# A change to a kernel

A Trainium2 kernel in raw Bass. Each change is traced through the code before it is run; then its result is given, and at the end why.

## The inputs

From the reference program:

~~~python
D_MODEL = 1024
BATCH = 1
SEQ = 256
DEPTH = 2
GRID_W = 64
D_GROUP = 256
N_GROUPS = 4
D_MIX = N_GROUPS * D_GROUP
HEAD_DIM = 64
CONV_A_WIDTH = 31
CONV_B_WIDTH = 3
SWA_Q_HEADS = D_GROUP // HEAD_DIM
SWA_KV_HEADS = 2
SWA_WINDOW = 128
SWA_BLOCK = 128
NA_HEADS = D_GROUP // HEAD_DIM
NA_KH_MAX = 8
NA_KW = 16
ROPE_THETA = 10000.0
EPS = 1e-6
NEG_INF = -1e30
SPLIT_SIZES = (
    D_GROUP, D_GROUP, D_GROUP,
    D_GROUP, D_GROUP, D_GROUP, D_GROUP,
    SWA_Q_HEADS * HEAD_DIM, SWA_KV_HEADS * HEAD_DIM,
    SWA_KV_HEADS * HEAD_DIM, D_GROUP,
    NA_HEADS * HEAD_DIM, NA_HEADS * HEAD_DIM,
    NA_HEADS * HEAD_DIM, D_GROUP,
)
D_IN = sum(SPLIT_SIZES)
D_MIX_2 = D_MODEL
FOX_WIDTH = D_MIX_2 // 4
DIL_WIDTH = D_MIX_2 // 4
HGRN_WIDTH = D_MIX_2 // 2
FOX_HEADS = FOX_WIDTH // HEAD_DIM
DIL_HEADS = DIL_WIDTH // HEAD_DIM
HGRN_EXPAND = 128
HGRN_HEADS = HGRN_WIDTH // HGRN_EXPAND
HGRN_VDIM = HGRN_WIDTH // HGRN_HEADS
HGRN_FDIM = HGRN_HEADS * HGRN_EXPAND
def setup_inputs(seed=0):
    out = dict(first_inputs(seed))
    for name, value in second_inputs(seed + 1).items():
        if name != "x":
            out[name + "_2"] = value
    return out
def setup_inputs(seed=0):
    import zlib
    import numpy as np
    out = dict(_drawn_inputs(seed))
    spreads = {}
    factors = {'conv_a_b': 4.641,
     'ln_a_g': 3.039,
     'ln_a_b': 8.0,
     'swa_sink': 8.0,
     'na_rpb': 5.955,
     'ffn1_norm_2': 4.644,
     'mix_norm_2': 4.104,
     'hgrn_lower_bounds_2': 31.968,
     'hgrn_out_norm_2': 22.678,
     'ffn2_norm_2': 5.581,
     'final_norm_2': 8.283}
    for name, (base, spread) in spreads.items():
        noise = np.random.default_rng([zlib.crc32(name.encode()), seed]).standard_normal(out[name].shape)
        drawn = base * np.exp(spread * noise) if base else spread * noise
        out[name] = jnp.asarray(drawn.astype(out[name].dtype))
    for name, factor in factors.items():
        out[name] = (out[name] * factor).astype(out[name].dtype)
    return out
~~~

## The kernel

This version passes the check below. Parts that the changes do not touch are left out, as marked.

~~~python
from contextlib import ExitStack
import numpy as np
import concourse.bass as bass
from concourse import mybir
F32 = mybir.dt.float32
F32R = mybir.dt.float32r
I32 = mybir.dt.int32
ACT = mybir.ActivationFunctionType
ALU = mybir.AluOpType
P = 128
TOKENS = 256
D = 1024
# ... lines 13 to 18 left out
TPU = 2
NR = 5
NS = 6
WARM = 46
PHASES = (("b1", 0), ("b1", 1), ("f1", 0), ("mix", 0), ("f2", 0), ("f1", 1), ("mix", 1), ("f2", 1))
TILES = {"b1": 72, "mix": 72, "f1": 132, "f2": 132}
Y_ORDER = {"b1": (4, 5, 6, 7, 0, 1, 2, 3), "mix": (0, 1, 2, 3, 4, 5, 6, 7)}
C_HEADS = (0, 2, 1, 3)
GAIN = {("b1", 0): 0, ("b1", 1): 1, ("f1", 0): 2, ("mix", 0): 3, ("f2", 0): 4, ("f1", 1): 5,
        ("mix", 1): 6, ("f2", 1): 7}
# ... lines 29 to 44 left out
def constants():
# ... lines 46 to 68 left out
    put("negh", np.full((P, 16), -0.5))
# ... lines 70 to 73 left out
        if n < 32:
            second = np.arange(16) // n
            s = p[:, None] % 32
            msk[:, i - 2] = (s // (2 * n) == second[None]) & (s % (2 * n) < n)
    return c, np.ascontiguousarray(freq), msk.reshape(P, 5 * 16)
def turn_digits():
    pi = 314159265358979323846264338327950288419716939937510582097494459
    one = 1 << 100
    out = []
    for s in (24, 17, 10, 3, -4, -11):
        c = ((one << (s + 11)) * 10 ** 62 // (2 * pi) >> 11) % one
        if c >= one // 2:
            c -= one
        hi = (c + (1 << 83)) >> 84
        lo = c - (hi << 84)
        out.append((1.5 * 2.0 ** (23 + s), hi * 2.0 ** (-16 - s), lo * 2.0 ** (-100 - s)))
    return out, 10 ** 62 / (2 * pi), 2 * pi / 10 ** 62
UNIT = TPU * NCOL
START = tuple(sum(TILES[p] for p, _ in PHASES[:n]) for n in range(len(PHASES) + 1))
NTILES = START[-1]
NUNITS = NTILES // TPU
SPLIT_UNITS = 3
FUSED = PHASES.index(("f1", 0))
END = len(PHASES)
RBC_SLOT = {2: 0, 4: 1, 5: 0, 7: 1}
TURN_STEPS = 62
LAST_OUT = (("out", 3), ("out", "3b"))
# ... lines 101 to 106 stand in the diff
    "b1": ("sum", "gate", "cq", "ck", "dq", "dk", "sC0a", "sC0b", "sD0a", "sD0b", "tC00", "tC01", "sC1a", "sC1b",
           "tD00", "tD01", "sD1a", "sD1b", "tC10", "tC11", "tD10", "tD11", "zC", "zD", "yC", "yD", "conv", "bx", "yA", "bz"),
    "f": ("sum", "rbc"),
    "mix": ("lb", "ff", "sum", "cum", "f0", "f1", "qk0", "qk1", "qk2", "qk3", "fq0", "fq1", "fk0", "fk1", "sF0a", "sF0b",
            "m0", "tF00", "sF1a", "sF1b", "m1", "tF10", "tF11", "m2", "yF", "m3", "lq", "lk", "m4", "sL0a", "sL0b", "m5",
            "tL00", "sL1a", "sL1b", "m6", "tL10", "tL11", "m7", "yL", "o0", "o1", "g0", "g1"),
}
def bank_plan():
    plan, count, pair, turn = {}, [0] * 8, 0, 0
    def use(n, name, bank):
        plan[n, name] = bank, count[bank]
        count[bank] += 1
    for n, (kind, _) in enumerate(PHASES):
        for c in range(7 if kind in ("b1", "mix") else NFF):
            for t in range(2):
                use(n, ("in", c, t), 2 * pair + t)
            pair = 1 - pair
        for q in range(4):
            use(n, ("out", q), 2 * pair + q % 2)
            if n == END - 1 and q == 3:
                use(n, LAST_OUT[1], 2 * (1 - pair))
            if q % 2:
                pair = 1 - pair
        names = MISC[kind if kind in MISC else "f"]
        if n == FUSED:
            names = names + ("gfx",)
        for name in names:
# ... lines 134 to 146 left out
def program(nc, x_in, w_in, par_in, cst_in, lev_in, msk_in, pos_in, rpb_in, lng_in, lnb_in, out):
    ctx = ExitStack()
    def sb(name, shape, dt=F32, where=None):
        return (where or ctx).enter_context(nc.sbuf_tensor("s_" + name, shape, dt))
    def sem(name):
        return ctx.enter_context(nc.semaphore(name))
# ... lines 153 to 162 left out
    def x_block(part, n, k, tokens=slice(0, TOKENS)):
        at = TOKENS * k + (FEED_AT if k and PHASES[n][0] in ("f1", "f2") else 0)
# ... lines 165 to 188 left out
    rbc = sb("rbc", [P, 2, TOKENS])
    arena = ExitStack()
    hh = sb("hh", [P, NFT, TOKENS], F32R, arena)
    hl = sb("hl", [P, NFT, TOKENS], F32R, arena)
    gu = sb("gu", [P, 2, 2, TOKENS], F32, arena)
    sg = sb("sg", [P, 2, TOKENS], F32, arena)
    hb = sb("hb", [P, 2, TOKENS], F32, arena)
    arena.close()
    class Attention:
        def __init__(self, where, name, slots):
            self.s = sb(name + "_s", [P, 2, 4, TOKENS], F32, where)
            self.pt = sb(name + "_pt", [P, slots, 4, P], F32, where)
            self.stat = sb(name + "_stat", [P, 4, 4, 4], F32, where)
    arena = ExitStack()
    y1 = [sb(f"y1{j}", [P, 8, TOKENS], F32R, arena) for j in range(2)]
    ha = sb("ha", [P, 2, 256], F32, arena)
    hp = sb("hp", [P, 2, 286], F32, arena)
    acc = sb("acc", [P, 2, 256], F32, arena)
    an = sb("an", [P, 2, 256], F32, arena)
    az = sb("az", [P, 2, 256], F32, arena)
    ln = sb("ln", [P, 2, 256], F32, arena)
    cr1 = sb("cr1", [P, 2, 384], F32, arena)
    cr2 = sb("cr2", [P, 2, 384], F32, arena)
    cv = sb("cv", [P, 2, 128], F32, arena)
    cqt = sb("cqt", [P, 2, TOKENS], F32, arena)
    ckt = sb("ckt", [P, TOKENS], F32, arena)
    dqk = sb("dqk", [P, 2, 512], F32, arena)
# ... lines 216 to 222 stand in the diff
    bp = sb("bp", [P, 2, 258], F32, arena)
    bacc = sb("bacc", [P, 2, 256], F32, arena)
    bz = sb("bz", [P, 2, 256], F32, arena)
    cdz = sb("cdz", [P, 2, 512], F32, arena)
    bst = sb("bst", [P, 2, 6], F32, arena)
    bmv = sb("bmv", [P, 2, 2], F32, arena)
    lnr = sb("lnr", [P, 2], F32, arena)
    nsk = sb("nsk", [P, 4], F32, arena)
    at1 = Attention(arena, "at1", 8)
    arena.close()
    arena = ExitStack()
    y2 = [sb(f"y2{j}", [P, 4, TOKENS], F32R, arena) for j in range(2)]
    y2r = [sb(f"y2r{j}", [P, 4, TOKENS], F32R, arena) for j in range(2)]
    fd = sb("fd", [P, 4, TOKENS], F32, arena)
    span = sb("span", [P, 4 * TOKENS], F32, arena)
    fg = sb("fg", [P, 2, 512], F32, arena)
    kk = sb("kk", [P, 2, 512], F32, arena)
    qq = sb("qq", [P, 2, 512], F32, arena)
    hv = qq
    ho = sb("ho", [P, 2, 512], F32, arena)
    qkt = sb("qkt", [P, 2, 4, TOKENS], F32, arena)
    am = sb("am", [P, 4, 2, P], F32, arena)
    near = sb("near", [P, 8, 32], F32, arena)
    ax = sb("ax", [P, 4, P], F32, arena)
    dj = sb("dj", [P, P], mybir.dt.bfloat16, arena)
    dia = sb("dia", [P, 2, 4], F32, arena)
    hs = sb("hs", [P, 2, 4], F32, arena)
    fqk = sb("fqk", [P, 2, 2, 4, 66], F32, arena)
    vv = sb("vv", [P, 2, 512], F32, arena)
    fqt = sb("fqt", [P, 4, TOKENS], F32, arena)
    fkt = sb("fkt", [P, 4, TOKENS], F32, arena)
    fz = sb("fz", [P, 4, 2, 4], F32, arena)
    rt = kk[:, 0, :].rearrange("p (n h i) -> p n h i", n=4, i=8)
# ... lines 256 to 261 stand in the diff
    dlqk = fqk[:, :, :, :, :].rearrange("p t a h d -> p t (a h d)")[:, :, 0:512]
    ident = cst[:, CST["ident"]:CST["ident"] + P]
    sums_at = (ssum[:, :], rbc[:, 1, :])
    def cview(name, n, start=0):
        return cst[:, CST[name] + start:CST[name] + start + n]
    def pcol(name, i):
        return par[:, PAR[name] + i:PAR[name] + i + 1]
    def pcols(name, i, n):
        return par[:, PAR[name] + i:PAR[name] + i + n]
    def gain_of(n, k):
        if n == FUSED:
            return gfg[:, k:k + 1]
        return pcol("gain", 8 * GAIN[PHASES[n]] + k)
    plan = bank_plan()
    ld_gain, ld_par, ld_cst, ld_first = sem("ld_gain"), sem("ld_par"), sem("ld_cst"), sem("ld_first")
    ld_x = [sem(f"ld_x{q}") for q in range(4)]
    ld_w = [sem(f"ld_w{i}") for i in range(NR)]
    ld_ln, ld_nab, ld_lev, ld_late, st_out = sem("ld_ln"), sem("ld_nab"), sem("ld_lev"), sem("ld_late"), sem("st_out")
    main_done = sem("main_done")
    filled = {b: sem(f"filled{b}") for b in range(4, 8)}
    emptied = [sem(f"emptied{b}") for b in range(8)]
    high_done, low_done = sem("high_done"), sem("low_done")
    xh_done, xl_done, xs_done = sem("xh_done"), sem("xl_done"), sem("xs_done")
    x0_high, x0_low = sem("x0_high"), sem("x0_low")
    sq_done, pair_done, sum_done, last_sq = sem("sq_done"), sem("pair_done"), sem("sum_done"), sem("last_sq")
    last_x, last_kept = sem("last_x"), sem("last_kept")
    ms_done, rms_step, rs_done, gfg_done = sem("ms_done"), sem("rms_step"), sem("rs_done"), sem("gfg_done")
    junk_done, gained = sem("junk_done"), sem("gained")
    sg_done, hb_done, hh_done, hl_done = sem("sg_done"), sem("hb_done"), sem("hh_done"), sem("hl_done")
    pads_done, nab_done, sig_done, conv_done = sem("pads_done"), sem("nab_done"), sem("sig_done"), sem("conv_done")
# ... lines 292 to 297 stand in the diff
    sink_done, den_done = sem("sink_done"), sem("den_done")
    low_s = {a: sem("low_s" + a) for a in "CDFL"}
    exp_s = {a: sem("exp_s" + a) for a in "CDFL"}
    norm_s = {a: sem("norm_s" + a) for a in "FL"}
    rec_s = {a: sem("rec_s" + a) for a in "CDFL"}
    lb_step, lb_exp, lb_done = sem("lb_step"), sem("lb_exp"), sem("lb_done")
    sel_done, ffw_done, turn_step, turn_sin = sem("sel_done"), sem("ffw_done"), sem("turn_step"), sem("turn_sin")
    am_zero, ones_done = sem("am_zero"), sem("ones_done")
    fzt_done, fz_step, fz_act, cum_done = sem("fzt_done"), sem("fz_step"), sem("fz_act"), sem("cum_done")
    fsig_done, kk_done, dia_done = sem("fsig_done"), sem("kk_done"), sem("dia_done")
    span_done, level_ready, am_done = sem("span_done"), sem("level_ready"), sem("am_done")
    last_done = [sem(f"last_done{q}") for q in range(4)]
    rot_done, turned_done = sem("rot_done"), sem("turned_done")
    hsq_done, hrms_step, hgate_done, y2h_done = sem("hsq_done"), sem("hrms_step"), sem("hgate_done"), sem("y2h_done")
    def half(tile, t):
        return 2 * tile + t + 1
    def projected(n, c, t):
        return half(START[n] + 8 * c + 7, t)
    def out_done(n, q):
        return half(START[n] + (88 + 11 * q + 10 if PHASES[n][0] in ("f1", "f2") else 56 + 8 + 2 * q + 1), 1)
    def bank(n, name):
        return plan[n, name][0]
    def psum(n, name):
        return pb[plan[n, name][0]]
    def full(n, name):
        b, before = plan[n, name]
        return filled[b], before + 1
    def fill(n, name):
        return filled[plan[n, name][0]], 1
    def gone(n, name):
        b, before = plan[n, name]
# ... lines 329 to 341 left out
    def yh_count(n, name):
        kind, l = PHASES[n]
        return (4 * l + ("yC", "yD", "yA", "yB").index(name) if kind == "b1" else 8 + 2 * l + ("yF", "yL").index(name)) + 1
# ... lines 345 to 353 left out
        return TOKENS if a in "CD" else P * (t + 1)
# ... lines 355 to 369 left out
    def pe_program(pe):
# ... lines 371 to 390 left out
        def project_features(n, tile, c, k):
# ... lines 392 to 398 left out
            if k == 0 and c not in STEADY:
                pe.wait_ge(x0_low, FEEDS.index(n) + 1)
# ... lines 401 to 410 left out
        def project_out(n, tile, q, pair, first, last):
            u, j = divmod(tile, TPU)
            s = u % NS
            if j == 0:
                pe.wait_ge(low_done, piece_of(tile))
            o2 = claim(n, ("out", q)) if first else psum(n, ("out", q))
            for m, (ah, al) in enumerate(pair):
                for v in range(2):
                    w = slice(NCOL * j + TOKENS * m + P * v, NCOL * j + TOKENS * m + P * (v + 1))
                    o = o2[:, TOKENS * v:TOKENS * (v + 1)]
                    pe.matmul(o, wh[:, s, w], ah, start=first and m == v == 0, stop=False, skip_group_check=True)
                    pe.matmul(o, wh[:, s, w], al, start=False, stop=False, skip_group_check=True)
                    r = pe.matmul(o, wl[:, s, w], ah, start=False, stop=last and m == 1, skip_group_check=True)
            r.then_inc(main_done, 2)
        def project_last(n, tile, pair, first, last):
            u, j = divmod(tile, TPU)
            s = u % NS
            if j == 0:
                pe.wait_ge(low_done, piece_of(tile))
            for v, name in enumerate(LAST_OUT):
                o = (claim(n, name) if first else psum(n, name))[:, 0:TOKENS]
                for m, (ah, al) in enumerate(pair):
                    w = slice(NCOL * j + TOKENS * m + P * v, NCOL * j + TOKENS * m + P * (v + 1))
                    pe.matmul(o, wh[:, s, w], ah, start=first and m == 0, stop=False, skip_group_check=True)
                    pe.matmul(o, wh[:, s, w], al, start=False, stop=False, skip_group_check=True)
                    r = pe.matmul(o, wl[:, s, w], ah, start=False, stop=last and m == 1, skip_group_check=True)
                r.then_inc(main_done, 1)
        def out_of_mixers(n, tile, i):
            g, q, m = i // 8, i % 8 // 2, i % 2
            kind, l = PHASES[n]
            ks = Y_ORDER[kind][4 * g + 2 * m:4 * g + 2 * m + 2]
            if q == 0:
                if kind == "b1" and ks[0] == 2:
                    pe.wait_ge(yb_done, l + 1)
                elif kind == "b1" and ks[0] == 0:
                    pe.wait_ge(*gone(n, "yA"))
                elif kind == "b1":
                    pe.wait_ge(y_done["C" if ks[0] == 4 else "D"], l + 1)
# ... lines 449 to 456 stand in the diff
                pe.wait_ge(hl_done, NFT * FEEDS.index(n) + f + 2)
            project = project_last if n == END - 1 and q == 3 else lambda n, tile, *a: project_out(n, tile, q, *a)
            project(n, tile, [(hh[:, j, :], hl[:, j, :]) for j in (f, f + 1)], f == 0, f == NFT - 2)
        def tiles(n, upto):
            kind = PHASES[n][0]
            while at[0] < START[n] + upto:
                tile = at[0]
                i = tile - START[n]
                if kind in ("b1", "mix"):
                    if i < 56:
                        project_tokens(n, tile, i // 8, i % 8)
                    else:
                        out_of_mixers(n, tile, i - 56)
                elif i < 88:
                    project_features(n, tile, i // 8, i % 8)
                else:
                    out_of_feed(n, tile, i - 88)
                at[0] += 1
        def turn(o, src, last):
            r = pe.transpose(o, src, ident)
            if last is not None:
                r.then_inc(*last)
        def norm_sums(n, kinds):
            ones = cview("ones", 2)
            pe.wait_ge(sum_done, sum_count(n, kinds - 1))
            o = claim(n, "sum")
            if n == 0:
# ... lines 484 to 504 left out
        def turn_weights(n, a, t):
            l = PHASES[n][1]
# ... lines 507 to 537 left out
        def mixers1(n):
            l = PHASES[n][1]
# ... lines 540 to 550 left out
            turn_block(n, "gate", lambda t, p: ha[:, t, P * p:P * (p + 1)])
# ... lines 552 to 575 left out
            for j, a in enumerate("CD"):
# ... lines 577 to 606 left out
        def mixers2(n):
            l = PHASES[n][1]
# ... lines 609 to 743 left out
        for _ in range(WARM):
            pe.matmul(pb[7][:, 0:P], junk[:, 1, :], junk[:, 1, :], start=True, stop=True)
        for n, (kind, _) in enumerate(PHASES):
            if kind == "b1":
                mixers1(n)
            elif kind == "mix":
# ... lines 750 to 762 left out
    def act_program(act):
        at = [0]
        def copy(o, src, scale=1.0):
            return act.activation(o, src, ACT.Copy, scale=scale)
        def split(n, upto):
            while at[0] < min(START[n] // TPU + upto, NUNITS):
                u = at[0]
                r, s, parts = u % NR, u % NS, TPU if u < SPLIT_UNITS else 1
                w = UNIT // parts
                if u >= NS:
                    act.wait_ge(main_done, 2 * TPU * (u - NS + 1))
                for c in range(parts):
# ... lines 775 to 778 left out
                    copy(wh[:, s, w * c:w * (c + 1)], wraw[:, r, w * c:w * (c + 1)]).then_inc(high_done, 1)
                at[0] += 1
        def input_high(n, q):
# ... lines 782 to 788 left out
            for k in (2 * q, 2 * q + 1):
                copy(x_block(xh, n, k), x[:, k, :], gain_of(n, k)).then_inc(xh_done, 1)
# ... lines 791 to 801 left out
        def next_input(n, at_units):
            for q in range(4):
# ... lines 804 to 807 left out
                else:
# ... lines 809 to 811 left out
                    copy(y[:, 2 * q, :], x[:, 2 * q, :], pcol("gl", 2 * q))
                    copy(y[:, 2 * q + 1, :], x[:, 2 * q + 1, :], pcol("gl", 2 * q + 1)).then_inc(gained, 1)
            if n + 1 in FEEDS:
                copy(x0[:, 0, :], x[:, 0, :], gain_of(n + 1, 0)).then_inc(x0_high, 1)
            if n + 1 == END:
                act.wait_ge(*full(END, "last2"))
                copy(ssum[:, :], psum(END, "last2")[:, 0:TOKENS]).then_inc(last_kept, 1)
        def exponential(n, a, t):
            l = PHASES[n][1]
# ... lines 821 to 833 left out
        def turned_weights(n, a, t, kt, before):
            name = f"t{a}{t}{kt}"
            act.wait_ge(*full(n, name))
            if before:
                act.wait_ge(*full(n, before))
            copy(at_of(a).pt[:, turned_slot(a, t, kt), :, :].rearrange("p h q -> p (h q)"), psum(n, name)[:, :]).then_inc(*empty(n, name))
        def y_high(n, name, parts, k):
            act.wait_ge(*full(n, name))
            copy(flat(parts[0][:, k:k + 2, :]), psum(n, name)[:, :]).then_inc(yh_done, 1)
        def mixers1(n):
            l = PHASES[n][1]
# ... lines 845 to 847 left out
            for t in range(2):
                act.wait_ge(main_done, projected(n, 0, t))
                act.activation(ha[:, t, :], psum(n, ("in", 0, t))[:, 256:512], ACT.Sigmoid, scale=r(t)).then_inc(sig_done, 1)
            def padded():
                act.wait_ge(*full(n, "gate"))
                copy(hp[:, :, 15:271], psum(n, "gate")[:, :].rearrange("p (c t) -> p c t", c=2)).then_inc(*empty(n, "gate"))
            def window_values():
                for t in range(2):
                    act.wait_ge(main_done, projected(n, 1, t))
                    copy(cv[:, t, :], psum(n, ("in", 1, t))[:, 384:512], r(t)).then_inc(cv_done, 1)
# ... lines 858 to 867 left out
            for t in range(2):
                act.wait_ge(main_done, projected(n, 2, t))
                o = psum(n, ("in", 2, t))
                copy(dqk[:, t, 0:256], o[:, 0:256], rs8[:, NORM[n], t:t + 1])
                copy(dqk[:, t, 256:512], o[:, 256:512], r(t)).then_inc(*empty(n, ("in", 2, t)))
            split(n, 18)
            act.wait_ge(*full(n, "cq"))
            copy(flat(cqt[:, :, :]), psum(n, "cq")[:, :]).then_inc(*empty(n, "cq"))
            act.wait_ge(*full(n, "dq"))
            copy(flat(dqt[:, :, :]), psum(n, "dq")[:, :]).then_inc(*empty(n, "dq"))
            act.wait_ge(*full(n, "dk"))
            copy(flat(dkt[:, :, :]), psum(n, "dk")[:, :]).then_inc(*empty(n, "dk"))
# ... lines 880 to 886 left out
            for t in range(2):
                act.wait_ge(main_done, projected(n, 3, t))
                copy(dv[:, t, :], psum(n, ("in", 3, t))[:, 0:256], r(t)).then_inc(dv_done, 1)
                copy(az[:, t, :], psum(n, ("in", 3, t))[:, 256:512], r(t)).then_inc(*empty(n, ("in", 3, t)))
            split(n, 22)
            turned_weights(n, "D", 0, 0, None)
            turned_weights(n, "D", 0, 1, None)
            exponential(n, "D", 1)
            split(n, 25)
            if l == 0:
                for j in range(2):
                    act.wait_ge(lb_step, 2 + j)
                    act.activation(lbt[:, 1 + j, :], lbt[:, 1 + j, :], ACT.Exp).then_inc(lb_exp, 1)
            for t in range(2):
                act.wait_ge(main_done, projected(n, 4, t))
                act.activation(cdz[:, t, :], psum(n, ("in", 4, t))[:, :], ACT.Silu, scale=r(t)).then_inc(
                    *empty(n, ("in", 4, t)))
            turned_weights(n, "C", 1, 0, None)
            turned_weights(n, "C", 1, 1, None)
            turned_weights(n, "D", 1, 0, None)
            turned_weights(n, "D", 1, 1, None)
            for t in range(2):
                act.wait_ge(*gone(n, ("in", 3, t)))
            act.activation(az[:, :, :], az[:, :, :], ACT.Silu).then_inc(az_done, 1)
            split(n, 26)
            split(n, 27)
            for a, z in (("C", zc), ("D", zd)):
                act.wait_ge(*full(n, "z" + a))
                copy(z[:, :], psum(n, "z" + a)[:, :]).then_inc(*empty(n, "z" + a))
# ... lines 916 to 921 stand in the diff
                copy(bcx[:, t, :], psum(n, ("in", 5, t))[:, 0:256], r(t)).then_inc(bcx_done, 1)
            split(n, 30 if l else 31)
            act.wait_ge(*full(n, "bx"))
            copy(bp[:, :, 1:257], psum(n, "bx")[:, :].rearrange("p (c t) -> p c t", c=2)).then_inc(*empty(n, "bx"))
            def normed_silu():
                act.wait_ge(affine_done, 2 * l + 2)
                act.activation(an[:, :, :], an[:, :, :], ACT.Silu).then_inc(act_a_done, 1)
            if l:
                split(n, 30)
                normed_silu()
                split(n, 33)
            else:
                split(n, 32)
            for t in range(2):
                act.wait_ge(main_done, projected(n, 6, t))
                act.activation(bz[:, t, :], psum(n, ("in", 6, t))[:, 256:512], ACT.Silu, scale=r(t)).then_inc(bsilu_done, 1)
            if not l:
                split(n, 33)
                normed_silu()
            split(n, 34 if l else 35)
            y_high(n, "yA", y1, 0)
            split(n, 35)
            act.wait_ge(*gone(n, "bz"))
            copy(flat(y1[0][:, 2:4, :]), flat(bacc[:, :, :])).then_inc(yh_done, 1)
            next_input(n, (38, 39, 40, 41))
        def feed(n):
            fi = FEEDS.index(n)
            def gate(c):
# ... lines 950 to 952 left out
            def hidden_high(c):
                for j in range(2):
                    act.wait_ge(hb_done, NFT * fi + 2 * c + j + 1)
                    copy(hh[:, 2 * c + j, :], hb[:, j, :]).then_inc(hh_done, 1)
            split(n, 10 if n == FUSED else 8)
            for name, slot in (("rbc", RBC_SLOT[n]),) + ((("gfx", 1),) if n == FUSED else ()):
                act.wait_ge(*full(n, name))
                copy(rbc[:, slot, :], psum(n, name)[:, 0:TOKENS]).then_inc(*empty(n, name))
# ... lines 961 to 972 left out
        def mixers2(n):
            l = PHASES[n][1]
# ... lines 975 to 977 left out
            act.wait_ge(*full(n, "lb"))
            copy(lbb, psum(n, "lb")[:, :]).then_inc(*empty(n, "lb"))
            split(n, 6)
            act.wait_ge(*full(n, "ff"))
            copy(fzt[:, :], psum(n, "ff")[:, 0:TOKENS]).then_inc(fzt_done, 1)
# ... lines 983 to 1001 left out
            for h in range(4):
                if h == 2:
                    split(n, 16)
                act.wait_ge(*full(n, f"qk{h}"))
                copy(qkt[:, :, h, :], psum(n, f"qk{h}")[:, :].rearrange("p (a b) -> p a b", a=2)).then_inc(*empty(n, f"qk{h}"))
            split(n, 17)
            for t in range(2):
                act.wait_ge(main_done, projected(n, 2, t))
                o = [psum(n, ("in", 2, t))[:, 256 * j:256 * (j + 1)].rearrange("p (h d) -> p h d", h=4) for j in range(2)]
                copy(fqk[:, t, 0, :, 0:64], o[0], rs8[:, NORM[n], t:t + 1])
                copy(fqk[:, t, 1, :, 0:64], o[1], r(t)).then_inc(*empty(n, ("in", 2, t)))
            split(n, 18)
            for p in range(2):
                act.wait_ge(*full(n, f"fq{p}"))
                copy(flat(fqt[0:66, 2 * p:2 * p + 2, :]), psum(n, f"fq{p}")[0:66, :]).then_inc(*empty(n, f"fq{p}"))
            split(n, 20)
            exponential(n, "F", 0)
            split(n, 21)
            for t in range(2):
                act.wait_ge(main_done, projected(n, 3, t))
                copy(vv[:, t, :], psum(n, ("in", 3, t))[:, :], r(t)).then_inc(*empty(n, ("in", 3, t)))
            split(n, 22)
            exponential(n, "F", 1)
            split(n, 25)
            turned_weights(n, "F", 1, 1, None)
            act.wait_ge(*full(n, "fk1"))
            for t in range(2):
                act.wait_ge(main_done, projected(n, 4, t))
# ... lines 1030 to 1035 stand in the diff
            copy(flat(fqt[:, 0:2, :]), psum(n, "lq")[:, :]).then_inc(*empty(n, "lq"))
            split(n, 28)
            exponential(n, "L", 0)
            act.wait_ge(*full(n, "f1"))
            for t in range(2):
                act.wait_ge(main_done, projected(n, 5, t))
                act.activation(fg[:, t, :], psum(n, ("in", 5, t))[:, :], ACT.Sigmoid, scale=r(t)).then_inc(*empty(n, ("in", 5, t)))
            split(n, 31)
            exponential(n, "L", 1)
            split(n, 32)
            turned_weights(n, "L", 1, 1, "yF")
            act.wait_ge(*full(n, "m7"))
            copy(flat(ax[:, :, :]), psum(n, "m7")[:, :]).then_inc(*empty(n, "m7"))
            split(n, 33)
            act.wait_ge(dia_done, 8 * (l + 1))
            for t in range(2):
                act.wait_ge(main_done, projected(n, 6, t))
                copy(hv[:, t, :], psum(n, ("in", 6, t))[:, :], r(t)).then_inc(*empty(n, ("in", 6, t)))
            y_high(n, "yL", y2, 2)
            split(n, 34)
            for i in range(8):
                t, h = divmod(i, 4)
                act.wait_ge(*gone(n, f"o{t}"))
                if 8 * l + i > 1:
                    act.wait_ge(hsq_done, 8 * l + i - 1)
                act.activation(junk[:, h % 2, 0:P], ho[:, t, P * h:P * (h + 1)], ACT.Square,
                               accum_out=hs[:, t, h:h + 1]).then_inc(hsq_done, 1)
            split(n, 36)
            for k in range(4):
                act.wait_ge(*full(n, f"g{k // 2}"))
                copy(y2r[0][:, k, :], psum(n, f"g{k // 2}")[:, TOKENS * (k % 2):TOKENS * (k % 2 + 1)],
# ... lines 1067 to 1071 left out
        copy(junk[:, 0, 0:1], junk[:, 0, 0:1])
# ... lines 1073 to 1079 left out
        for n, (kind, _) in enumerate(PHASES):
            if kind == "b1":
                mixers1(n)
            elif kind == "mix":
# ... lines 1084 to 1086 left out
    def dve_program(dve):
        at = [0]
        def split(n, upto):
            while at[0] < min(START[n] // TPU + upto, NUNITS):
                u = at[0]
                r, s, parts = u % NR, u % NS, TPU if u < SPLIT_UNITS else 1
                w = UNIT // parts
                for c in range(parts):
                    dve.wait_ge(high_done, pieces(u) + c + 1)
                    part = slice(w * c, w * (c + 1))
                    dve.tensor_tensor(wl[:, s, part], wraw[:, r, part], wh[:, s, part].bitcast(F32),
                                      ALU.subtract).then_inc(low_done, 1)
                at[0] += 1
        def input_low(n, q):
            for k in (2 * q, 2 * q + 1):
                dve.wait_ge(xh_done, x_parts(n) + k + 1)
                dve.scalar_tensor_tensor(x_block(xl, n, k), x[:, k, :], gain_of(n, k), x_block(xh, n, k).bitcast(F32), ALU.mult,
                                         ALU.subtract).then_inc(xl_done, 1)
        def next_input(n, scale, at_units):
            for q in range(4):
# ... lines 1107 to 1111 left out
                if n + 1 == END and q == 3:
                    for v, name in enumerate(LAST_OUT):
# ... lines 1114 to 1122 left out
            if n + 1 in FEEDS:
                dve.wait_ge(x0_high, FEEDS.index(n + 1) + 1)
                dve.scalar_tensor_tensor(x0[:, 1, :], x[:, 0, :], gain_of(n + 1, 0), x0[:, 0, :].bitcast(F32), ALU.mult,
                                         ALU.subtract).then_inc(x0_low, 1)
        def mean_squares(n):
            i = NORM[n]
            sums = lambda kind: psum(n, "sum")[:, 4 * kind:4 * kind + 4].rearrange("p (t s) -> p t s", s=2)[:, :, 0]
            dve.wait_ge(*full(n, "sum"))
# ... lines 1131 to 1135 left out
        def scores_low(n, a, t, mask, scale, before, sink=None):
            l = PHASES[n][1]
            nk, slot, st = keys_of(a, t), SLOT[a, t], at_of(a).stat[:, stat_slot(a, t), :, :]
            if before:
                dve.wait_ge(*full(n, before))
            for h in range(4):
                name = f"s{a}{t}" + "ab"[h % 2]
                if h < 2:
                    dve.wait_ge(*full(n, name))
# ... lines 1145 to 1148 left out
            if sink is not None:
# ... lines 1150 to 1152 left out
                dve.tensor_tensor(st[:, 2, :], st[:, 0, :], sink[:, :], ALU.subtract).then_inc(sink_done, 1)
        def reciprocals(n, a, t):
            l = PHASES[n][1]
# ... lines 1156 to 1161 left out
        def normalise(n, a, t):
            l = PHASES[n][1]
# ... lines 1164 to 1168 left out
        def y_low(n, name, parts, k):
            dve.wait_ge(yh_done, yh_count(n, name))
            dve.tensor_tensor(flat(parts[1][:, k:k + 2, :]), psum(n, name)[:, :], flat(parts[0][:, k:k + 2, :]).bitcast(F32),
                              ALU.subtract).then_inc(*empty(n, name))
        def lower_bounds_start():
# ... lines 1174 to 1178 left out
            dve.tensor_tensor(e0, lb[0], m, ALU.subtract).then_inc(lb_step, 1)
            dve.tensor_tensor(e1, lb[1], m, ALU.subtract).then_inc(lb_step, 1)
        def lower_bounds_end():
# ... lines 1182 to 1193 left out
            dve.tensor_tensor(c[0], e0, e0, ALU.subtract).then_inc(lb_step, 1)
            dve.wait_ge(lb_step, 9)
            dve.tensor_tensor(c[1], c[1], e0, ALU.subtract).then_inc(lb_step, 1)
# ... lines 1197 to 1202 left out
        def forget_weights():
            dve.memset(ffw[:, 64:], 0.0).then_inc(ffw_done, 1)
            for l in range(2):
                w = pcols("ffw", 32 * l, 32).rearrange("p (k h) -> p k h", h=4)
                dve.tensor_tensor(ffw[:, 32 * l:32 * (l + 1)].rearrange("p (k h) -> p k h", h=4), w,
                                  pcols("gain", 8 * GAIN["mix", l], 8).unsqueeze(2).to_broadcast([P, 8, 4]),
                                  ALU.mult).then_inc(ffw_done, 1)
        def mixers1(n):
            l = PHASES[n][1]
# ... lines 1212 to 1262 left out
            def product(a, z):
                dve.wait_ge(*gone(n, "z" + a))
                dve.wait_ge(*full(n, "y" + a))
                dve.tensor_tensor(z[:, :], z[:, :], psum(n, "y" + a)[:, :], ALU.mult).then_inc(*empty(n, "y" + a))
            def product_low(a, z, k):
                dve.wait_ge(yh_done, yh_count(n, "y" + a))
                dve.tensor_tensor(flat(y1[1][:, k:k + 2, :]), z[:, :], flat(y1[0][:, k:k + 2, :]).bitcast(F32),
                                  ALU.subtract).then_inc(y_done[a], 1)
# ... lines 1271 to 1291 left out
            def layer_stats():
                o = psum(n, "conv")
                dve.wait_ge(*full(n, "conv"))
# ... lines 1295 to 1299 left out
            def layer_scale():
                o = psum(n, "conv")
                dve.wait_ge(lnr_done, 2 * l + 2)
                for t in range(2):
                    i = dve.tensor_scalar(an[:, t, :], o[:, 256 * t:256 * (t + 1)], bmv[:, t, 0:1], lnr[:, t:t + 1],
                                          ALU.subtract, ALU.mult)
# ... lines 1306 to 1313 left out
            for t in range(2):
                dve.wait_ge(sig_done, 2 * l + t + 1)
                dve.scalar_tensor_tensor(ha[:, t, :], psum(n, ("in", 0, t))[:, 0:256], r(t), ha[:, t, :], ALU.mult,
# ... lines 1317 to 1333 left out
            dve.wait_ge(*full(n, "ck"))
# ... lines 1335 to 1352 left out
            conv(19 if l else 16)
            low_d(1, "tD01")
            split(n, 22)
            if not l:
                lower_bounds_start()
            conv(21 if l else 17)
            reciprocals(n, "C", 1)
            split(n, 23)
            conv(22 if l else 19)
            split(n, 24)
            conv(24 if l else 20)
            reciprocals(n, "D", 1)
            conv(25 if l else 21)
            gated("C", 0)
            gated("D", 1)
            if not l:
                lower_bounds_end()
            split(n, 25)
            conv(28 if l else 24)
            if not l:
                forget_weights()
            split(n, 26)
            conv(29 if l else 26)
            split(n, 27)
            conv(31 if l else 27)
            product("C", zc)
            product("D", zd)
# ... lines 1380 to 1385 stand in the diff
                short_gate()
                split(n, 29)
                layer_stats()
                layer_scale()
                split(n, 30)
                short_conv(0, 1)
                conv_gate()
                short_conv(1, 2)
                split(n, 31)
                short_conv(2, 3)
            else:
                conv(31)
                short_gate()
                split(n, 30)
                layer_stats()
                split(n, 31)
                layer_scale()
                short_conv(0, 1)
                split(n, 32)
                short_gate_z()
                conv_gate()
                short_conv(1, 3)
                split(n, 33)
            if l:
                split(n, 32)
                short_gate_z()
            split(n, 33)
            y_low(n, "yA", y1, 0)
            split(n, 35 if l else 34)
            dve.wait_ge(*full(n, "bz"))
            dve.wait_ge(bconv_done, 6 * l + 6)
            dve.tensor_tensor(flat(bacc[:, :, :]), flat(bacc[:, :, :]), psum(n, "bz")[:, :], ALU.mult).then_inc(*empty(n, "bz"))
            dve.wait_ge(yh_done, yh_count(n, "yB"))
            dve.tensor_tensor(flat(y1[1][:, 2:4, :]), flat(bacc[:, :, :]), flat(y1[0][:, 2:4, :]).bitcast(F32),
                              ALU.subtract).then_inc(yb_done, 1)
            next_input(n, 1.0, (37, 38, 39, 40))
        def feed(n):
            fi = FEEDS.index(n)
# ... lines 1424 to 1435 left out
            def hidden_low(c):
                for j in range(2):
                    dve.wait_ge(hh_done, NFT * fi + 2 * c + j + 1)
                    dve.tensor_tensor(hl[:, 2 * c + j, :], hb[:, j, :], hh[:, 2 * c + j, :].bitcast(F32),
                                      ALU.subtract).then_inc(hl_done, 1)
# ... lines 1441 to 1465 left out
        def mixers2(n):
            l = PHASES[n][1]
# ... lines 1468 to 1482 left out
            dve.tensor_tensor(fz[:, 3, :, :], fz[:, 2, :, :], fz[:, 1, :, :], ALU.subtract).then_inc(fz_step, 1)
# ... lines 1484 to 1489 left out
            dve.wait_ge(*full(n, "cum"))
# ... lines 1491 to 1494 left out
            for h in range(4):
                name = f"f{h // 2}"
                dve.wait_ge(*full(n, name))
# ... lines 1498 to 1523 left out
            for p in range(2):
                dve.wait_ge(*full(n, f"fk{p}"))
                dve.tensor_copy(flat(fkt[0:66, 2 * p:2 * p + 2, :]), psum(n, f"fk{p}")[0:66, :]).then_inc(*empty(n, f"fk{p}"))
            def advance(i):
                m = 1 << i
                dve.wait_ge(*full(n, f"m{i}"))
# ... lines 1530 to 1535 left out
            def blocks(i):
# ... lines 1537 to 1539 left out
                dve.wait_ge(*full(n, name))
# ... lines 1541 to 1562 left out
            def turned_weights(a, t, before):
                name = f"t{a}{t}0"
                dve.wait_ge(*full(n, name))
                if before:
                    dve.wait_ge(*full(n, before))
# ... lines 1568 to 1572 left out
            def turn_dilated(t):
# ... lines 1574 to 1583 left out
                dve.wait_ge(rot_done, 2 * l + t + 1)
                dve.tensor_tensor(x1, tmp[0], tmp[1], ALU.subtract).then_inc(turned_done, 1)
                dve.tensor_tensor(x2, tmp[2], tmp[3], ALU.add).then_inc(turned_done, 1)
            def head_values(t):
                dve.wait_ge(*full(n, f"o{t}"))
                for h in range(4):
                    i = dve.scalar_tensor_tensor(ho[:, t, hd(h)], hv[:, t, hd(h)], dia[:, t, h:h + 1],
                                                 psum(n, f"o{t}")[:, hd(h)], ALU.mult, ALU.add)
                i.then_inc(*empty(n, f"o{t}"))
            split(n, 20)
            low_fox(0)
            advance(0)
            blocks(0)
            split(n, 21)
            normalise(n, "F", 0)
            split(n, 22)
            turned_weights("F", 0, None)
            low_fox(1)
            advance(1)
            blocks(1)
            split(n, 24)
            normalise(n, "F", 1)
            turned_weights("F", 1, None)
            advance(2)
            blocks(2)
            split(n, 25)
            dve.wait_ge(turn_sin, 2)
# ... lines 1611 to 1616 stand in the diff
            split(n, 27)
            dve.wait_ge(*full(n, "lk"))
            dve.tensor_copy(flat(fkt[:, 0:2, :]), psum(n, "lk")[:, :]).then_inc(*empty(n, "lk"))
            advance(4)
            blocks(4)
            split(n, 28)
            low_dil(0)
            advance(5)
            blocks(5)
            normalise(n, "L", 0)
            split(n, 30)
            turned_weights("L", 0, "yF")
            low_dil(1)
            advance(6)
            blocks(6)
            normalise(n, "L", 1)
            split(n, 32)
            turned_weights("L", 1, "yF")
            y_low(n, "yL", y2, 2)
            head_values(0)
            split(n, 33)
            head_values(1)
            split(n, 34)
            dve.wait_ge(hrms_step, 2 * l + 2)
            for t in range(2):
                dve.wait_ge(*gone(n, ("in", 5, t)))
                dve.wait_ge(*gone(n, f"o{t}"))
# ... lines 1644 to 1647 left out
            for k in range(4):
                dve.wait_ge(y2h_done, 4 * l + 2 * (k // 2) + 2)
                i = dve.scalar_tensor_tensor(
                    y2r[1][:, k, :], psum(n, f"g{k // 2}")[:, TOKENS * (k % 2):TOKENS * (k % 2 + 1)], pcol("hn", 4 * l + k),
                    y2r[0][:, k, :].bitcast(F32), ALU.mult, ALU.subtract)
# ... lines 1653 to 1659 left out
        for n, (kind, _) in enumerate(PHASES):
            if kind == "b1":
                mixers1(n)
            elif kind == "mix":
# ... lines 1664 to 1667 left out
        dve.wait_ge(*full(END, "last"))
# ... lines 1669 to 1673 left out
    def pool_program(pool):
        def add_squares(n):
            for q in range(3 if n == END else 4):
                for kind in range(kinds_of(n)):
# ... lines 1678 to 1680 left out
                    if q == 0:
                        if n:
                            pool.wait_ge(*full(n - 1, "sum"))
# ... lines 1684 to 1716 left out
        def mixers1(n):
            l = PHASES[n][1]
# ... lines 1719 to 1732 left out
            for j, src in enumerate((lng_in, lnb_in)):
# ... lines 1734 to 1749 left out
        def rotation():
# ... lines 1751 to 1763 left out
            for d, (magic, hi, lo) in enumerate(digits):
                after()
                pool.tensor_scalar(h, a, magic, magic, ALU.add, ALU.subtract).then_inc(turn_step, 1)
                after()
                pool.tensor_tensor(a, a, h, ALU.subtract).then_inc(turn_step, 1)
# ... lines 1769 to 1771 left out
                pool.tensor_scalar(m, f, whole, whole, ALU.add, ALU.subtract).then_inc(turn_step, 1)
                after()
                pool.tensor_tensor(f, f, m, ALU.subtract).then_inc(turn_step, 1)
# ... lines 1775 to 1787 left out
            for dst, quarter in ((sind, 0.0), (cosd, 0.25)):
# ... lines 1789 to 1791 left out
                pool.tensor_scalar(m, t1, whole, whole, ALU.add, ALU.subtract).then_inc(turn_step, 1)
                after()
                pool.tensor_tensor(t1, t1, m, ALU.subtract).then_inc(turn_step, 1)
# ... lines 1795 to 1798 left out
        def mixers2(n):
            l = PHASES[n][1]
# ... lines 1801 to 1818 left out
        for n, (kind, _) in enumerate(PHASES):
            if kind == "b1":
                mixers1(n)
            elif kind == "mix":
# ... lines 1823 to 1833 left out
    def sp_program(sp):
# ... lines 1835 to 1840 left out
        def load_bias(n):
            if n:
                sp.wait_ge(*gone(n - 1, ("out", 3)))
            sp.dma_start(nab[:, :, :, :].rearrange("p a b c -> p (a b c)"), rpb_in[PHASES[n][1]]).then_inc(ld_nab, 16)
        load_x(0)
        for j, landed in enumerate((ld_w[0], ld_first)):
# ... lines 1847 to 1868 left out
    with nc.Block() as block:
        @block.sync
        def _(e):
            sp_program(e)
        @block.scalar
        def _(e):
            act_program(e)
        @block.vector
        def _(e):
            dve_program(e)
        @block.gpsimd
        def _(e):
            pool_program(e)
        @block.tensor
        def _(e):
# ... lines 1884 to 1886 left out
def block1_columns():
    at = {g: 256 * i for i, g in enumerate(B1_GROUPS)}
# ... lines 1889 to 1899 left out
def pack_weights(a, phases):
    out = np.empty((sum(TILES[p] for p, _ in phases), P, NCOL), np.float32)
# ... lines 1902 to 1919 left out
    for p, l in phases:
        if p == "b1":
            chunks(a["w_in"][l][:, block1_columns()])
            mixed(a["w_out"][l][block1_rows()], Y_ORDER[p])
        elif p == "mix":
# ... lines 1925 to 1965 left out
def arrays_of(a, phases=PHASES):
# ... lines 1967 to 1986 left out
~~~

## The check

Each version is built for the chip and then run in the instruction-level simulator with its race detector on. The run must end, and the outputs must be finite and agree with the reference within bounds. A version can fail by a data race, a semaphore race, a deadlock, NaN or inf, wrong values, a read of memory that it has not written, or a refusal by the build. The simulator fills memory that was never written with NaN and refuses most reads of bytes that still belong to an earlier tile. The race detector takes semaphore waits and drains, with what follows from them, as order. Queue order serves between TensorE's matmuls and transposes, except in the row-tile case below; on another engine it does not order a compute instruction's write after an earlier compute instruction's read, whatever the distance. It also counts as data races, when nothing orders them, two engines on one PSUM bank and 32-partition quadrant, reads included; two matmuls from different row tiles of one tiling mode into one bank and quadrant; and two Pool instructions in which different Q7 cores both read or both write the same 16 partitions, the cores being counted from each operand's start partition. A wait on an engine's compute instruction covers its earlier compute instructions. Most reads of SBUF or PSUM bytes last written under another tensor's name are refused, padding included.

## Change 1, to the kernel above

~~~diff
--- before.py
+++ after.py
@@ -101,6 +101,7 @@
 FEED_AT = 48
 STEADY = (0, 1, 2, 6)
 FEEDS = [n for n, (kind, _) in enumerate(PHASES) if kind in ("f1", "f2")]
+MIXERS = [n for n, (kind, _) in enumerate(PHASES) if kind in ("b1", "mix")]
 NORM = {n: n for n in range(END)}
 NORM[END] = 11
 MISC = {
@@ -216,7 +217,10 @@
     dv = sb("dv", [P, 2, 256], F32, arena)
     dqt = sb("dqt", [P, 2, TOKENS], F32, arena)
     dkt = sb("dkt", [P, 2, TOKENS], F32, arena)
-    zd = sb("zd", [P, 512], F32, arena)
+    sb("gap4", [P, 16], F32, arena)
+    yt1 = sb("yt1", [P, 2 * TOKENS], F32R, arena)
+    yt1 = [yt1[:, TOKENS * j:TOKENS * (j + 1)] for j in range(2)]
+    zd = ha[:, :, :].rearrange("p t c -> p (t c)")
     zc = cr1[:, :, :].rearrange("p t c -> p (t c)")[:, 0:512]
     nab = sb("nab", [P, 2, 16, 64], F32, arena)
     bcx = sb("bcx", [P, 2, 256], F32, arena)
@@ -256,6 +260,8 @@
     fzt = sb("fzt", [P, TOKENS], F32, arena)
     at2 = Attention(arena, "at2", 3)
     y = at2.s[:, :, :, :].rearrange("p a h k -> p (a h) k")
+    yt2 = sb("yt2", [P, 2 * TOKENS], F32R, arena)
+    yt2 = [yt2[:, TOKENS * j:TOKENS * (j + 1)] for j in range(2)]
     arena.close()
     lbb = qkt[:, 0, 0:2, :].rearrange("p b c -> p (b c)")
     qd, kd = qkt[:, 0, :, :], qkt[:, 1, :, :]
@@ -292,6 +298,7 @@
     bn_done, lnr_done, affine_done, act_a_done = sem("bn_done"), sem("lnr_done"), sem("affine_done"), sem("act_a_done")
     ya_done, cv_done, dv_done, rope_done = sem("ya_done"), sem("cv_done"), sem("dv_done"), sem("rope_done")
     yh_done, az_done = sem("yh_done"), sem("az_done")
+    yt_high, yt_low = sem("yt_high"), sem("yt_low")
     gate_done = {a: sem("gate_done" + a) for a in "CD"}
     y_done = {a: sem("y_done" + a) for a in "CD"}
     bcx_done, bconv_done, bsilu_done, yb_done = sem("bcx_done"), sem("bconv_done"), sem("bsilu_done"), sem("yb_done")
@@ -449,8 +456,11 @@
                 else:
                     pe.wait_ge(*gone(n, {0: "yF", 2: "yL", 4: "g0", 6: "g1"}[ks[0]]))
             parts = y1 if kind == "b1" else (y2r if ks[0] > 3 else y2)
-            project_out(n, tile, q, [tuple(p[:, k % (8 if kind == "b1" else 4), :] for p in parts) for k in ks],
-                        g == m == 0, g == m == 1)
+            pair = [tuple(p[:, k % (8 if kind == "b1" else 4), :] for p in parts) for k in ks]
+            if i in ((0, 6) if kind == "b1" else (2,)):
+                pe.wait_ge(yt_low, MIXERS.index(n) + 1)
+                pair[0] = tuple(yt1 if kind == "b1" else yt2)
+            project_out(n, tile, q, pair, g == m == 0, g == m == 1)
         def out_of_feed(n, tile, i):
             q, f = i // 11, 2 * (i % 11)
             if q == 0:
@@ -916,6 +926,7 @@
             for a, z, k in (("C", zc, 4), ("D", zd, 6)):
                 act.wait_ge(*gone(n, "y" + a))
                 copy(flat(y1[0][:, k:k + 2, :]), z[:, :]).then_inc(yh_done, 1)
+            copy(yt1[0], zc[:, 0:TOKENS]).then_inc(yt_high, 1)
             split(n, 29)
             for t in range(2):
                 act.wait_ge(main_done, projected(n, 5, t))
@@ -1030,6 +1041,8 @@
                 o = psum(n, ("in", 4, t))
                 copy(dlqk[:, t, 0:256], o[:, 0:256], rs8[:, NORM[n], t:t + 1])
                 copy(dlqk[:, t, 256:512], o[:, 256:512], r(t)).then_inc(*empty(n, ("in", 4, t)))
+            act.wait_ge(*full(n, "yF"))
+            copy(yt2[0], psum(n, "yF")[:, 0:TOKENS]).then_inc(yt_high, 1)
             y_high(n, "yF", y2, 0)
             split(n, 27)
             act.wait_ge(*full(n, "lq"))
@@ -1380,6 +1393,8 @@
             conv(31 if l else 28)
             product_low("C", zc, 4)
             product_low("D", zd, 6)
+            dve.wait_ge(yt_high, MIXERS.index(n) + 1)
+            dve.tensor_tensor(yt1[1], zc[:, 0:TOKENS], yt1[0].bitcast(F32), ALU.subtract).then_inc(yt_low, 1)
             conv(31 if l else 29)
             split(n, 28)
             if l:
@@ -1611,6 +1626,8 @@
             dve.wait_ge(dia_done, 8 * (l + 1))
             turn_dilated(0)
             turn_dilated(1)
+            dve.wait_ge(yt_high, MIXERS.index(n) + 1)
+            dve.tensor_tensor(yt2[1], psum(n, "yF")[:, 0:TOKENS], yt2[0].bitcast(F32), ALU.subtract).then_inc(yt_low, 1)
             y_low(n, "yF", y2, 0)
             advance(3)
             blocks(3)
~~~

### Trace

1. The hunks in order.
- `MIXERS`: the phase numbers of kind b1 or mix, which are 0, 1, 3, 6.
- b1 arena: `zd` [P,512] goes; `gap4` [P,16] and `yt1` [P,512] F32R come; `zd` becomes a view of `ha`.
- mix arena: `yt2` [P,512] F32R is added after `at2`.
- Semaphores `yt_high`, `yt_low`.
- `out_of_mixers`: for i = 0, 6 (b1) or i = 2 (mix), PE waits on `yt_low` and `pair[0]` becomes `yt1` or `yt2`.
- ScalarE b1: `yt1[0]` copied from `zc[:, 0:256]`.
- ScalarE mix: `yt2[0]` copied from PSUM "yF".
- VectorE b1: `yt1[1]` from `zc` and `yt1[0]`.
- VectorE mix: `yt2[1]` from PSUM "yF" and `yt2[0]`.

2. Counts. Phase 0 waits for `MIXERS.index(0) + 1` = 1, phase 1 for 2, phase 3 for 3, phase 6 for 4. Each mixer phase increments `yt_high` once on ScalarE and `yt_low` once on VectorE. The waits match the increments. Could increment 2 of `yt_high` come before the wait for 1? It follows `gone(1, "yD")`, a VectorE increment issued after that wait. Each semaphore has a single incrementing engine, so each value has one source.

3. Operand choice. With `g, q, m = i // 8, i % 8 // 2, i % 2`:
- b1, i = 0: g 0, q 0, m 0, `ks` = (4, 5). i = 6: q 3, m 0, `ks` = (4, 5). `pair[0]` was `y1[*][:, 4, :]`, written from `zc[:, 0:256]`. `yt1` holds the same high and low parts.
- mix, i = 2: q 1, m 0, `ks` = (0, 1). `pair[0]` was `y2[*][:, 0, :]`, from "yF" columns 0:256. `yt2` matches.
Shapes are [P,256] F32R, the same as the operands replaced. Values agree if the accesses are ordered.

4. b1, `yt1[0]`. ScalarE reads `zc` after `act.wait_ge(*gone(n, "yC"))`, which `product("C", zc)` increments on the write of `zc`. The read is ordered. VectorE reads `yt1[0]` after `yt_high`, and reads `zc` after `product_low` waited on `yh_done`, which follows `gone(n, "yC")`. PE reads both halves after `yt_low`. For phase 1: is the rewrite of `yt1[0]` ordered after PE's i = 6 read in phase 0? ScalarE has waited on `main_done` at `projected(1, 0, t)`, a later PE instruction that covers earlier ones. VectorE's rewrite of `yt1[1]` follows through `yt_high`.

5. Later writes to `cr1` (under `zc`) in phase 1. The new reads are covered by `yt_low`, which PE waits on at i = 0, before any phase 1 projection. The `cr1` writer lines are left out.

6. `zd` in `ha`. ScalarE writes `zd` after `full(n, "zD")`. Earlier users of `ha` in the phase:
- ScalarE's sigmoid write, waited on by VectorE through `sig_done`.
- VectorE's `scalar_tensor_tensor` on `ha`, and PE's `turn_block(n, "gate", ...)` reading `ha`. "gate" comes before "zD" in `MISC` and in PE's program, so `full(n, "zD")` covers that read. The wait by PE on VectorE's write is in lines left out.
Next phase: the sigmoid write to `ha` follows `projected(1, 0, t)`. PE earlier waited on `y_done["D"]` at i = 1 (`ks` = (6, 7)), incremented by `product_low("D", zd, 6)`, which follows ScalarE's read of `zd` through `yh_done`. The name stays `s_ha` throughout, and all 512 columns are written before being read.

7. Arena aliasing of `yt1`. Bytes per partition from the arena start: `y1` 16384; `ha` 2048, `hp` 2288, `acc`, `an`, `az`, `ln` 8192 give 28912; `cr1`, `cr2` 6144 give 35056; `cv` 1024, `cqt` 2048, `ckt` 1024, `dqk` 4096 give 43248; `dv`, `dqt`, `dkt` 6144 give 49392. `gap4` moves `yt1` to about 49456..51504, alignment padding aside, and everything after moves by 64 bytes. NFT is 22 (11 tiles of 2), so `hh` and `hl` take 45056, `gu` ends at 49152, `sg` at 51200, `hb` at 53248. `yt1` overlaps `sg` and `hb`, first written in phase 2. PE's last read of `yt1`, i = 6 of phase 1, precedes the phase 2 projections that feed `sg`. The `sg` writer lines are left out. The growth is 64 bytes.

8. Space of the mix arena: 2048 bytes more. The total cannot be formed, because the persistent tensors are left out.

9. mix, ScalarE side. The order is: wait `full(n, "yF")`; copy to `yt2[0]` reading "yF"[:, 0:256], incrementing `yt_high`; then `y_high(n, "yF", y2, 0)`, which waits on `full` again (already met) and reads "yF"[:, :], incrementing `yh_done`.

10. mix, VectorE side. It waits `yt_high` >= 3 (phase 3), then reads "yF"[:, 0:256] in the new `tensor_tensor`. Only afterwards does `y_low` run `dve.wait_ge(yh_done, yh_count(n, name))`. One PSUM input and one SBUF input is a legal operand set.

11. Is the new VectorE read ordered against the `y_high` copy? `yt_high` fires at completion of the first copy and covers ScalarE instructions up to that one. The `y_high` copy is the next instruction. Earlier VectorE waits include `turn_sin`, `dia_done`, and `rot_done` in `turn_dilated`. For one of them to cover `y_high`, it would have to be incremented by something that follows that copy. `turn_dilated` handles `dlqk`, whose copies precede `y_high` on ScalarE; part of that function is left out, and no printed wait there names `yh_done`. In the other direction, `y_high` waits only on `filled`, a PE semaphore, and so is not held until `yt_low`. In the old code the `yh_done` wait stood before VectorE's only read of "yF". The new read is placed ahead of it.

12. Both accesses cover all 128 partitions of the one bank `pb[plan[3, "yF"][0]]`. The Trainium skill, "PSUM — Partial Sum Buffer", states that two different engines on one bank and quadrant collide, a ScalarE read with a VectorE read included, even on disjoint columns. The check counts this pair as a data race. The missing order does not depend on timing; it arises in phase 3 and again in phase 6.

13. Deadlock? ScalarE's new copy needs `full(n, "yF")`, which `y_high` needed at the same point. VectorE's new wait precedes a wait on a later ScalarE instruction. PE's `yt_low` wait at i = 0 needs a ScalarE copy issued before `split(n, 29)` and a VectorE instruction before `split(n, 28)`. The weights for i = 0 (tile 56, unit 28) already need a `split` that reaches unit 28 on both engines. No cycle appears.

14. Weighing. The b1 changes close on `gone(n, "yC")`, `yt_high`, `yt_low` and `y_done["D"]`, so phases 0 to 2 should run through. The first fault expected is in phase 3: VectorE's read of "yF" for `yt2[1]` is unordered with ScalarE's `y_high` read of the same bank, on every schedule. A space refusal from step 8 would come earlier, but no printed line shows it. The forecast is a data race.

Verdict before the run: it fails with a data race (chance of passing: 5 in 100).

### Result

The version failed with a data race.

~~~text
PsumBankConflict: PSUM bank conflict (core 0): DVE READ(pb7) and the earlier Activation READ(pb7) both use PSUM bank 7, partitions 0-31, and nothing orders them: the earlier instruction is Activation instruction #446 and engine DVE is only synchronized with Activation instructions through #445.
Prior Instruction I-1891 : ACT Activation wait:S[filled7]>=22 out=[dt.float32r@s_y20_set:[[1024, 128], [1, 512]]] in=[dt.float32@pb7_set:[[512, 128], [1, 512]], 0, 1, 0] func=ActivationFunctionType.Copy  update:S[yh_done]++1
Current Instruction I-4473 : DVE TensorTensor wait:S[yt_high]>=3 out=[dt.float32r@s_yt2_set+256:[[512, 128], [1, 256]]] in=[dt.float32@pb7_set:[[512, 128], [1, 256]], dt.float32@s_yt2_set:[[512, 128], [1, 256]]] op=AluOpType.subtract  update:S[yt_low]++1
Prior Instruction Traceback:
  File 
~~~

## Trying a fix

Steps 9 to 12 found this fault: Activation I-1891, the `y_high` copy that updates `yh_done`, and DVE I-4473, which waits only for `yt_high` >= 3, both read pb7 in phase 3. DVE is synchronized through #445, not #446. The repair needs `yh_done` before the new read.

~~~diff
--- before.py
+++ after.py
@@ -1628,4 +1628,5 @@
             turn_dilated(1)
             dve.wait_ge(yt_high, MIXERS.index(n) + 1)
+            dve.wait_ge(yh_done, yh_count(n, "yF"))
             dve.tensor_tensor(yt2[1], psum(n, "yF")[:, 0:TOKENS], yt2[0].bitcast(F32), ALU.subtract).then_inc(yt_low, 1)
             y_low(n, "yF", y2, 0)
~~~

The wait asks for 9 in phase 3 and 11 in phase 6, the counts `y_low` already uses, so both ScalarE reads of "yF" finish before VectorE reads the bank. The bank is still released only by `y_low`, after the new read. ScalarE's `y_high` waits on PE alone, so no cycle arises. No space changes. The printed b1 counterpart reads only SBUF. A hidden fault in the later use of `yt2` remains possible but unlikely. Chance of passing: 93 in 100.

The patched version passed the check.

The pass confirms the order in phases 3 and 6 and bears out the forecast; the patched version was not run on a chip. The patch cures the fault and gives up only the overlap of the two reads, which the bank does not allow. The new wait also covers the `yt_high` wait above it. Issuing the `yt2[0]` copy after `y_high` on ScalarE would be another mend, not tried.

## Why change 1 failed

The deciding rule comes from the checker and from the Trainium skill, "PSUM — Partial Sum Buffer", which agree: two engines on one bank and quadrant collide, reads included. Before the change, `dve.wait_ge(yh_done, yh_count(n, name))` inside `y_low` held VectorE's only read of "yF" until `y_high` had completed. A chip would be harmed when the reads overlap: the skill page reports status 1004 and mostly wrong data for colliding readers.

The trace in hindsight. Steps 11 and 12 decided the case and hold. Step 11 rested partly on left-out lines, the incrementers of `turn_sin`, `dia_done` and `rot_done`; the message settles that none covers the `y_high` copy. Steps 5, 6 and 7 also rested on left-out lines, and step 7 inferred NFT = 22. The failing run, which reached phase 3, settles step 8's space doubt, since the build accepted the kernel. The patched version's pass clears the b1 changes and the later use of `yt2` in the simulator only. Step 12's repeat in phase 6 was never seen to fail, because the failing run stopped in phase 3.

To carry over. When a change adds a PSUM access on one engine, a read included, check that every access by another engine to the same bank and 32-partition quadrant is ordered before it or after it, including the instruction issued right after the one waited on. A wait inside a helper such as `y_low` does not protect a read inserted ahead of the call.
